# A change to a kernel

A Trainium2 kernel in raw Bass for eight cores. Each change is traced through the code before it is run; then its result is given, and at the end why.

## The inputs

From the reference program:

~~~python
D_MODEL = 1024
BATCH = 4
SEQ = 8192
DEPTH = 2
A_WIDTH = D_MODEL // 2
CONV_WIDTH = 3
B_WIDTH = D_MODEL // 2
POOL_WINDOWS = (2, 4, 8, 16)
B_GROUPS = len(POOL_WINDOWS)
B_GROUP_DIM = B_WIDTH // B_GROUPS
EVEN_IN = 4 * A_WIDTH + 2 * B_WIDTH
EVEN_MIX = A_WIDTH + B_WIDTH
C_WIDTH = D_MODEL
C_HEADS = 8
C_HEAD_DIM = C_WIDTH // C_HEADS
CHUNK = 128
ODD_IN = 3 * C_WIDTH
N_EVEN = (DEPTH + 1) // 2
N_ODD = DEPTH // 2
EPS = 1e-6
def setup_inputs(seed: int = 0) -> dict:
    key = jax.random.key(seed)
    ks = jax.random.split(key, 16)
    f32 = jnp.float32
    nrm = lambda k, shape, s: jax.random.normal(k, shape, f32) * s
    return {
        "x": nrm(ks[0], (BATCH, SEQ, D_MODEL), 1.0),
        "pre_norm": 1.0 + nrm(ks[1], (DEPTH, D_MODEL), 0.05),
        "post_norm": 1.0 + nrm(ks[2], (DEPTH, D_MODEL), 0.05),
        "even_w_in": nrm(ks[3], (N_EVEN, D_MODEL, EVEN_IN), D_MODEL ** -0.5),
        "even_conv_w": nrm(ks[4], (N_EVEN, CONV_WIDTH, A_WIDTH), CONV_WIDTH ** -0.5),
        "even_pool_w": nrm(ks[5], (N_EVEN, B_GROUPS, B_GROUP_DIM, B_GROUP_DIM), B_GROUP_DIM ** -0.5),
        "even_pool_scale": 1.0 + nrm(ks[6], (N_EVEN, B_WIDTH), 0.1),
        "even_w_out": nrm(ks[7], (N_EVEN, EVEN_MIX, D_MODEL), EVEN_MIX ** -0.5),
        "odd_w_in": nrm(ks[8], (N_ODD, D_MODEL, ODD_IN), D_MODEL ** -0.5),
        "odd_ln_g": 1.0 + nrm(ks[9], (N_ODD, C_WIDTH), 0.05),
        "odd_ln_b": nrm(ks[10], (N_ODD, C_WIDTH), 0.02),
        "odd_w_s": nrm(ks[11], (N_ODD, C_HEADS, CHUNK, CHUNK), CHUNK ** -0.5),
        "odd_b_s": 1.0 + nrm(ks[12], (N_ODD, C_HEADS, CHUNK), 0.1),
        "odd_w_out": nrm(ks[13], (N_ODD, C_WIDTH, D_MODEL), C_WIDTH ** -0.5),
    }
~~~

## The kernel

This version passes the check below. Parts that the changes do not touch are left out, as marked.

~~~python
import numpy as np
import concourse.bass as bass
import concourse.mybir as mybir
from concourse.bass_utils import run_bass_kernel_spmd
from contextlib import ExitStack
F32 = mybir.dt.float32
BF16 = mybir.dt.bfloat16
AF = mybir.ActivationFunctionType
ALU = mybir.AluOpType
NCORES = 8
D = 1024
T = 512
NT = 8
NB = 2 * NT
HAL = 16
EPS = 1e-6
NA = 120
NA2 = 384
RING = 6
def layer_of(k):
    return 0 if k < NT else 1
def _order():
# ... lines 23 to 28 left out
    st += [("w0", 0, n) for n in range(5, 9)]
    for k in range(NB):
        p, n = k - 1, k + 1
        last = n == NB
        def nxt(*kinds):
            return [] if last else [(kind, n, i) for kind, i in kinds]
        def prv(*kinds):
            return [] if p < 0 else [(kind, p, i) for kind, i in kinds]
# ... lines 37 to 41 left out
        if k == 1:
            head += [("ldr", 0, 0), ("ldr", 0, 1)]
        mid1 = prv(("st", 0), ("ldr", 2))
        mid2 = prv(("st", 1), ("ldr", 3))
        mid2 += [("ldr", k, 0), ("ldr", k, 1)] if k >= 1 else []
        if k + 2 < NB:
            mid2 += [("ldp", k + 2, 0), ("ldp", k + 2, 1)] if k >= 1 else []
        mid3 = prv(("st", 2))
# ... lines 50 to 53 left out
        if k == 1:
            head = [("ldr", 0, 0), ("ldr", 0, 1), ("ldp", 2, 0), ("ldp", 2, 1), ("ldp", 2, 2), ("ldp", 2, 3)]
        def out(u):
            return prv(("out", u), ("pvar", u))
# ... lines 58 to 96 left out
        else:
# ... lines 98 to 116 left out
            st += [("S", k, 7), ("H", k, 7), ("yh", k, 7)]
    k = NB - 1
    st += [("out", k - 1, 3), ("pvar", k - 1, 3), ("pst", k - 1, 3), ("st", k - 1, 3), ("ldr", k, 2), ("ldr", k, 3)]
    for u in range(4):
        st += [("out", k, u), ("pvar", k, u), ("pg", k, u), ("pst", k, u), ("st", k, u)]
    return st
ORDER = _order()
def _numbered(kinds):
    return {s: n + 1 for n, s in enumerate(s for s in ORDER if s[0] in kinds)}
def build_nc():
    TOK = NT * T
# ... lines 128 to 145 left out
    with es:
        def sb(name, shape, dtype):
            return es.enter_context(nc.sbuf_tensor(name, shape, dtype))
        def ps(name, shape, dtype):
            return es.enter_context(nc.psum_tensor(name, shape, dtype))
        def sem(name):
            return es.enter_context(nc.semaphore(name))
        Win = sb("Win", [128, 24, 8, 128], BF16)
        Wout0 = sb("Wout0", [128, 8, D], BF16)
        Wv = sb("Wv", [128, 8, D], BF16)
        Wout = [Wout0[:, :, :], Win[:, 16:24, :, :].rearrange("p s k n -> p (s k n)").rearrange(
            "p (k n) -> p k n", k=8)]
        hT = [sb(f"hT{i}", [128, 8, T], BF16) for i in range(2)]
        yT = [sb(f"yT{i}", [128, 8, T], BF16) for i in range(2)]
        hTh = sb("hTh", [128, 8, HAL], BF16)
        ring = [sb(f"ring{i}", [128, D], F32) for i in range(RING)]
        xs = [sb(f"xs{i}", [128, D], BF16) for i in range(4)]
        hbuf = [sb(f"hbuf{j}", [128, 2 + T], F32) for j in range(4)]
        xpbuf = [sb(f"xpbuf{j}", [128, HAL + T], F32) for j in range(4)]
        tmpa = [sb(f"tmpa{i}", [128, T], F32) for i in range(2)]
        tmps = [sb(f"tmps{i}", [128, T], F32) for i in range(2)]
        tmpc = [sb(f"tmpc{i}", [128, T], F32) for i in range(2)]
        tmpz = [sb(f"tmpz{i}", [128, T], F32) for i in range(2)]
        tmpw = [sb(f"tmpw{i}", [128, HAL + T], F32) for i in range(2)]
        tmpv, tmph = tmpa, tmps
        edge = sb("edge", [128, 4 * HAL], F32)
        vbuf = sb("vbuf", [128, 4, D], BF16)
        tmpo = [sb(f"tmpo{i}", [128, D], F32) for i in range(2)]
        gpo = sb("gpo_sb", [128, 2, D], F32)
        cst = sb("cstA", [128, NA], F32)
        cst2 = sb("cst2_sb", [128, NA2], F32)
        onesf = sb("onesf", [128, 128], F32)
        cterm = sb("cterm", [128, 8, 128], F32)
        wsT = sb("wsT_bf", [128, 8, 128], BF16)
        plw = sb("plw_bf", [128, 4, 128], BF16)
        identb = sb("identb", [128, 128], BF16)
        small = sb("small", [128, 346], F32)
        psG = [ps(f"psG{i}", [128, 2 * 512], F32) for i in range(3)]
        psO = ps("psO", [128, D], F32)
        s_cst, s_id, s_wst, s_bsb, s_plw, s_gpo = [
            sem(n) for n in ("cst_in", "ident_in", "wst_in", "bsb_in", "plw_in", "gpo_in")]
        s_ld = [sem(f"ring_in{i}") for i in range(RING)]
        s_st = [sem(f"stored{i}") for i in range(RING)]
        s_w0 = [sem(f"w0_{i}_in") for i in range(12)]
        s_wo = [sem(f"wout{i}_in") for i in range(2)]
        s_wv = sem("wv_in")
        s_wxp = [sem(f"wxp{j}_in") for j in range(4)]
        s_wz = [sem(f"wz{h}_in") for h in range(8)]
        s_ones, s_zero, s_rcnt, s_ident, s_masked, s_rows, s_cterm = [
            sem(n) for n in ("ones_done", "zeroed", "rcnt_done", "ident_done", "masked", "rowsums", "cterm_done")]
        p_tr, p_ch, p_ss, p_fold, p_v, p_sv, p_out = [
            sem(n) for n in ("pe_tr", "pe_chunk", "pe_ss", "pe_fold", "pe_v", "pe_sv", "pe_out")]
        a_table, a_sq, a_xs, a_fold, a_xa, a_za, a_xp, a_zp, a_vn, a_zh, a_po = [
            sem(n) for n in ("act_table", "act_sq", "act_xs", "act_fold", "act_xa", "act_za", "act_xp", "act_zp", "act_vn", "act_zh", "act_po")]
        d_var, d_xs, d_hT, d_halo, d_h, d_g, d_c1, d_c2, d_xh, d_sum, d_pool, d_edge, d_yb, d_bn, d_agg, d_lnv, \
            d_nm, d_sv, d_uz, d_pv, d_to, d_pg, d_tr, d_gm = [
                sem(n) for n in ("dve_var", "dve_xs", "dve_hT", "dve_halo", "dve_h", "dve_g", "dve_c1", "dve_c2",
                                 "dve_xh", "dve_sum", "dve_pool", "dve_edge", "dve_yb", "dve_bn", "dve_agg",
                                 "dve_lnv", "dve_nm", "dve_sv", "dve_uz", "dve_pv", "dve_to", "dve_pg", "dve_tr", "dve_gm")]
        g_r, g_c0, g_ya, g_lr, g_yh, g_pr, g_add = [
            sem(n) for n in ("pool_r", "pool_c0", "pool_ya", "pool_lr", "pool_yh", "pool_pr", "pool_add")]
        block = es.enter_context(nc.Block())
        cwc = lambda j, i: cst[:, 16 + j * 3 + i:17 + j * 3 + i]
        pscl = lambda j: cst[:, 28 + j:29 + j]
        lngc = lambda h: cst[:, 32 + h:33 + h]
        lnbc = lambda h: cst[:, 40 + h:41 + h]
        neghalf = lambda n: cst[:, 112:112 + n]
        rcnt = lambda g: small[:, 282 + g * 16:298 + g * 16]
        identf = cst2[:, 0:128]
        maskv = cst2[:, 128:256]
        blk = cst2[:, 256:384]
        wxp = Wv[:, 4:8, :]
        wm = Wv[:, 0:2, :].rearrange("p k n -> p (k n)").bitcast(F32)
        par = lambda k: max(k, 0) % 2
        col = lambda k, a, b: small[:, par(k) * 140 + a:par(k) * 140 + b]
        c_ss = lambda k, a, b: col(k, a, b)
        c_var = lambda k, a, b: col(k, 16 + a, 16 + b)
        c_r = lambda k, a, b: col(k, 32 + a, 32 + b)
        c_pss = lambda k, u: col(k, 48 + u, 49 + u)
        c_pv = lambda k, u: col(k, 52 + u, 53 + u)
        c_pr = lambda k, u: col(k, 56 + u, 57 + u)
        c_ln = lambda k, u, a, b: col(k, 60 + u * 20 + a, 60 + u * 20 + b)
        nSq, nVar, nPre, nTr, nA, nB, nV, nH, nS, nOut, nSt = [
            _numbered((kind,)) for kind in ("sq", "var", "pre", "tr", "A", "B", "V", "H", "S", "out", "st")]
        realA = {s: n + 1 for n, s in enumerate(s for s in ORDER if s[0] == "A" and s[1] >= 0)}
        realB = {s: n + 1 for n, s in enumerate(s for s in ORDER if s[0] == "B" and s[1] >= 0)}
        nXs = nSq
        vcols = lambda k, j: (0, 1) if k < 0 else (j, j + 1) if k == 0 else (8 * j, 8 * j + 8)
        var_of = lambda k, u: ("var", k, u if k == 0 else u // 2)
        parts = {"A": ("xa", "gc", "za", "gb"), "B": ("xp", "zp"), "fold": ("f0", "f1"), "V": ("v0", "v1"), "H": ("z", "u"),
                 "S": ("s",), "tr": ("t",), "ssum": ("q",), "setup1": ("r0", "r1")}
        units, nCh = [], {}
        for s in ORDER:
            for part in () if s[0] == "tr" and s[1] >= 1 else (("ha",) if s[0] == "A" and s[1] < 0 else ("xp",) if s[0] == "B" and s[1] < 0
                         else parts.get(s[0], ())):
                units.append((s, part))
                if s[0] in ("A", "B", "H"):
                    nCh[s, part] = len(nCh) + 1
        last_chunk = {k: max(n for (s, _), n in nCh.items() if s[1] == k) for k in range(NB)}
        number = {q: n for n, q in enumerate(units)}
        def bank(s, part):
            n = number[s, part] % 6
            return psG[n // 2][:, (n % 2) * 512:(n % 2 + 1) * 512]
        uses = [s for s in ORDER if s[0] in ("ldp", "ldr")]
        use = {s: n for n, s in enumerate(uses)}
        row = lambda kind, k, u: ring[use[kind, k, u] % RING]
        parts_of = lambda s: 4 if s[0] == "ldp" and s[1] >= 1 else 1
        loaded = lambda kind, k, u: (s_ld[use[kind, k, u] % RING], 16 * sum(
            parts_of(uses[n]) for n in range(use[kind, k, u] % RING, use[kind, k, u] + 1, RING)))
        stored, out_of = {}, [0] * RING
        for s in ORDER:
            if s[0] == "st":
                r = use["ldr", s[1], s[2]] % RING
                out_of[r] += 1
                stored[s] = (s_st[r], 16 * out_of[r])
        def pso(k, u):
            return psO[:, :] if k < NB - 1 or u == 3 else psG[u][:, :]
        @block.sync
        def _(e):
            e.dma_start(out=cst[:, :], in_=cst_d[:, :]).then_inc(s_cst, 16)
            e.dma_start(out=cst2[:, :], in_=cst2_d[:, :]).then_inc(s_id, 16)
            def ring_free(s):
                n = use[s] - RING
                if n < 0:
                    return
                kind, k, u = uses[n]
                if kind == "ldp":
                    e.wait_ge(a_xs, nPre["pre", k, u])
                    if k < 1:
                        e.wait_ge(d_xs, nPre["pre", k, u])
                else:
                    e.wait_ge(*stored["st", k, u])
            for s in ORDER:
                kind, k, u = s
                if kind in ("ldp", "ldr"):
                    ti = max(k, 0) % NT
                    rows = HAL if k < 0 else 128
                    src = xh_d if k < 0 else (x_d if layer_of(k) == 0 else x1_d)[ti * T + u * 128:ti * T + u * 128 + 128, :]
                    ring_free(s)
                    if layer_of(k) == 1:
                        e.wait_ge(*stored["st", k - NT, u])
                    if k == 1 and kind == "ldp" and u == 0:
                        e.wait_ge(s_w0[2], 16)
                    if k == 1 and kind == "ldp" and u == 2:
                        e.wait_ge(s_w0[4], 16)
                    if parts_of(s) == 1:
                        e.dma_start(out=row(kind, k, u)[0:rows, :], in_=src).then_inc(loaded(kind, k, u)[0], 16)
                    else:
                        for a in range(4):
                            e.dma_start(out=row(kind, k, u)[32 * a:32 * a + 32, :].rearrange("j (g e) -> j g e", g=4),
                                        in_=src[:, 256 * a:256 * a + 256].rearrange("(g j) e -> j g e", j=32)
                                        ).then_inc(loaded(kind, k, u)[0], 16)
                    if s == ("ldp", 1, 3):
                        e.dma_start(out=gpo[:, :, :], in_=gpo_d.rearrange("p (l d) -> p l d", l=2)).then_inc(s_gpo, 16)
                    if s == ("ldp", 2, 3):
                        e.dma_start(out=wm, in_=wst_d[:, :]).then_inc(s_wst, 16)
                        e.dma_start(out=cterm[:, :, :], in_=bsb_d.rearrange("p (h t) -> p h t", h=8)).then_inc(s_bsb, 16)
                elif kind == "st":
                    ti = k % NT
                    dst = (x1_d if layer_of(k) == 0 else out_d)[ti * T + u * 128:ti * T + u * 128 + 128, :]
                    if k < NB - 1:
                        e.wait_ge(g_add, nOut["out", k, u])
                    else:
                        e.wait_ge(d_to, nOut["out", k, u])
                    e.dma_start(out=dst, in_=row("ldr", k, u)[:, :]).then_inc(stored[s][0], 16)
            for r in range(RING):
                e.wait_ge(s_st[r], 16 * out_of[r])
        @block.tensor
        def _(e):
            def bank_free(s, part):
                n = number[s, part] - 6
                if n >= 0:
                    released(*units[n])
            def released(q, part):
                if part == "ha" or part == "gc":
                    e.wait_ge(d_h, nA[q])
                elif part == "xa":
                    e.wait_ge(a_xa, nA[q])
                elif part == "za":
                    e.wait_ge(a_za, realA[q])
                elif part == "gb":
                    e.wait_ge(d_g, realA[q])
                elif part == "xp":
                    e.wait_ge(a_xp, nB[q])
                elif part == "zp":
                    e.wait_ge(a_zp, realB[q])
                elif part == "f0":
                    e.wait_ge(a_fold, 2 * q[2] + 1)
                elif part == "f1":
                    e.wait_ge(a_fold, 2 * q[2] + 2)
                elif part == "v0":
                    e.wait_ge(a_vn, 2 * nV[q] - 1)
                elif part == "v1":
                    e.wait_ge(a_vn, 2 * nV[q])
                elif part == "z":
                    e.wait_ge(a_zh, nH[q])
                elif part == "u":
                    e.wait_ge(d_uz, nH[q])
                elif part == "s":
                    e.wait_ge(d_sv, nS[q])
                elif part == "t":
                    e.wait_ge(d_hT, nTr[q])
                elif part == "q":
                    e.wait_ge(d_var, nVar["var", q[1], q[2]])
                elif part == "r0":
                    e.wait_ge(s_cterm, 4)
                elif part == "r1":
                    e.wait_ge(s_cterm, 8)
            def chunk(slot, dst, rhs, ready=None):
                for dk in range(8):
                    if ready is not None:
                        rows_ready(ready, dk)
                    i = e.matmul(out=dst, lhsT=Win[:, slot, dk, :], rhs=rhs[:, dk, :], start=(dk == 0), stop=(dk == 7))
                return i
            def rows_ready(k, dk):
                if k > 0:
                    e.wait_ge(d_gm, 8 * (k - 1) + dk + 1)
                elif dk == 0:
                    e.wait_ge(d_hT, nTr["tr", 0, 3])
            e.wait_ge(s_ident, 1)
            for s in ORDER:
                kind, k, j = s
                if kind == "tr" and k < 1:
# ... lines 369 to 444 left out
                elif kind == "out":
                    l = layer_of(k)
                    if k == NB - 1 and j < 3:
                        for b in (2 * j, 2 * j + 1):
                            released(*units[max(n for n in range(len(units)) if n % 6 == b)])
                    elif nOut[s] > 1:
                        e.wait_ge(d_to, nOut["out", NB - 2, 3] if k == NB - 1 else nOut[s] - 1)
                    if l == 0:
                        e.wait_ge(g_ya, realA["A", k, 3])
                        e.wait_ge(d_yb, realB["B", k, 3])
                    else:
                        e.wait_ge(g_yh, nH["H", k, 7])
                    if k in (0, NT):
                        e.wait_ge(s_wo[l], 64)
# ... lines 459 to 465 left out
        def _(e):
            e.wait_ge(s_zero, 1)
            e.activation(out=small[:, 281:282], in_=small[:, 280:281], func=AF.Square).then_inc(a_table, 1)
            for s in ORDER:
# ... lines 470 to 487 left out
                elif kind == "pre":
                    rows = HAL if k < 0 else 128
                    e.wait_ge(g_r, nVar[var_of(k, j)])
                    xi = xs[(nXs["sq", k, j] - 1) % 4]
                    if k >= 1:
# ... lines 493 to 499 left out
                    e.activation(out=xi.rearrange("p (c a i) -> p a c i", c=8, a=4)[0:rows, 0:2],
                                 in_=row("ldp", k, j).rearrange("p (a c i) -> p a c i", a=4, c=8)[0:rows, 0:2],
                                 func=AF.Copy, scale=c_r(k, j, j + 1)[0:rows, :]).then_inc(a_xs, 1)
                elif kind == "fold":
                    for half in range(2):
                        e.wait_ge(p_fold, 2 * j + 1 + half)
                        e.activation(out=Win[:, 6 * j + 4, 4 * half:4 * half + 4, :].rearrange("p k n -> p (k n)"),
                                     in_=bank(s, f"f{half}"), func=AF.Copy).then_inc(a_fold, 1)
                elif kind == "A" and k < 0:
                    e.wait_ge(p_ch, nCh[s, "ha"])
                    if nA[s] > 2:
                        e.wait_ge(d_h, nA[s] - 2)
                    e.activation(out=tmpa[nA[s] % 2][:, 0:2], in_=bank(s, "ha")[:, HAL - 2:HAL],
                                 func=AF.Copy).then_inc(a_xa, 1)
                elif kind == "A":
                    e.wait_ge(p_ch, nCh[s, "xa"])
                    if nA[s] > 2:
                        e.wait_ge(d_h, nA[s] - 2)
                    e.activation(out=tmpa[nA[s] % 2][:, :], in_=bank(s, "xa"), func=AF.Copy).then_inc(a_xa, 1)
                    e.wait_ge(p_ch, nCh[s, "za"])
                    if realA[s] > 2:
                        e.wait_ge(g_ya, realA[s] - 2)
                    e.activation(out=tmps[realA[s] % 2][:, :], in_=bank(s, "za"), func=AF.Silu).then_inc(a_za, 1)
                elif kind == "B" and k < 0:
                    e.wait_ge(p_ch, nCh[s, "xp"])
                    e.activation(out=xpbuf[j][:, 0:HAL], in_=bank(s, "xp")[:, 0:HAL], func=AF.Copy).then_inc(a_xp, 1)
                elif kind == "B":
                    e.wait_ge(p_ch, nCh[s, "xp"])
                    if k > 0:
                        e.wait_ge(d_xh, realB["B", k - 1, j])
                    e.activation(out=xpbuf[j][:, HAL:HAL + T], in_=bank(s, "xp"), func=AF.Copy).then_inc(a_xp, 1)
                    e.wait_ge(p_ch, nCh[s, "zp"])
                    if realB[s] > 2:
                        e.wait_ge(d_yb, realB[s] - 2)
                    e.activation(out=tmpz[realB[s] % 2][:, :], in_=bank(s, "zp"), func=AF.Silu).then_inc(a_zp, 1)
                elif kind == "vn":
                    e.wait_ge(d_nm, nV["V", k, j])
                    if k > NT:
                        e.wait_ge(p_sv, nS["S", k - 1, 7])
                    for eh in range(2):
                        e.activation(out=vbuf[:, j, eh * 512:(eh + 1) * 512], in_=bank(("V", k, j), f"v{eh}"),
                                     func=AF.Identity, bias=c_ln(k, j, 16, 17),
                                     scale=c_ln(k, j, 15, 16)).then_inc(a_vn, 1)
                elif kind == "H":
                    e.wait_ge(p_ch, nCh[s, "z"])
                    if nH[s] > 2:
                        e.wait_ge(g_yh, nH[s] - 2)
                    else:
                        e.wait_ge(g_ya, len(realA))
                    e.activation(out=tmph[nH[s] % 2][:, :], in_=bank(s, "z"), func=AF.Silu).then_inc(a_zh, 1)
                elif kind == "out":
                    e.wait_ge(p_out, nOut[s])
                    if k == NB - 1:
                        e.activation(out=vbuf[:, j, :], in_=pso(k, j), func=AF.Square,
                                     accum_out=c_pss(k, j)).then_inc(a_po, 1)
                        continue
                    if nOut[s] > 2:
                        e.wait_ge(g_add, nOut[s] - 2)
                    e.activation(out=tmpo[nOut[s] % 2][:, :], in_=pso(k, j), func=AF.Square,
                                 accum_out=c_pss(k, j)).then_inc(a_po, 1)
        @block.vector
        def _(e):
            nSum = 0
            e.wait_ge(s_cst, 16)
            e.wait_ge(s_zero, 1)
            e.reciprocal(out=small[:, 282:346], in_=cst[:, 48:112]).then_inc(s_rcnt, 1)
            e.wait_ge(s_id, 16)
            e.tensor_copy(out=identb[:, :], in_=identf).then_inc(s_ident, 1)
            for s in ORDER:
                kind, k, j = s
                l = layer_of(k)
                if kind == "var":
                    lo, hi = vcols(k, j)
                    if k < 1:
                        e.wait_ge(a_sq, nSq["sq", k, hi - 1])
                        src = c_ss(k, lo, hi)
                    else:
                        e.wait_ge(p_ss, 2 * (k - 1) + j + 1)
                        src = bank(("ssum", k, j), "q")[:, 0:8]
                    e.tensor_scalar(out=c_var(k, lo, hi), in0=src, scalar1=1.0 / D, scalar2=EPS, op0=ALU.mult,
                                    op1=ALU.add).then_inc(d_var, 1)
                elif kind == "pre" and k < 1:
                    rows = HAL if k < 0 else 128
                    xi = xs[(nXs["sq", k, j] - 1) % 4]
                    e.wait_ge(g_r, nVar[var_of(k, j)])
                    e.tensor_scalar(out=xi.rearrange("p (c a i) -> p a c i", c=8, a=4)[0:rows, 2:4],
                                    in0=row("ldp", k, j).rearrange("p (a c i) -> p a c i", a=4, c=8)[0:rows, 2:4],
                                    scalar1=c_r(k, j, j + 1)[0:rows, :], scalar2=None, op0=ALU.mult).then_inc(d_xs, 1)
                elif kind == "tr" and k >= 1:
                    e.wait_ge(a_xs, nPre["pre", k, j])
                    if k >= 2 and j == 0:
                        e.wait_ge(p_ch, last_chunk[k - 2])
                    e.transpose(out=hT[par(k)][:, :, j * 128:(j + 1) * 128],
                                in_=xs[(nXs["sq", k, j] - 1) % 4].rearrange("p (c t) -> p c t", c=8)).then_inc(d_tr, 1)
                elif kind == "gm":
                    e.wait_ge(d_tr, 4 * k)
                    for c in range(8):
                        e.tensor_scalar(out=hT[par(k)][:, c, :], in0=hT[par(k)][:, c, :],
                                        scalar1=cst[:, l * 8 + c:l * 8 + c + 1], scalar2=None,
                                        op0=ALU.mult).then_inc(d_gm, 1)
                elif kind == "tr":
                    rows = HAL if k < 0 else 128
                    dst = hTh[:, :, :] if k < 0 else hT[par(k)][:, :, j * 128:j * 128 + rows]
                    e.wait_ge(p_tr, nTr[s])
                    src = bank(s, "t").bitcast(BF16)
                    e.tensor_tensor(out=dst, in0=src.rearrange("p (k t) -> p k t", k=8)[:, :, 0:rows],
                                    in1=cst[:, l * 8:(l + 1) * 8].unsqueeze(2).to_broadcast([128, 8, rows]),
                                    op=ALU.mult).then_inc(d_hT, 1)
                elif kind == "A" and k < 0:
                    e.wait_ge(a_xa, nA[s])
                    e.tensor_tensor(out=hbuf[j][:, 0:2], in0=bank(s, "ha")[:, 2 * HAL - 2:2 * HAL],
                                    in1=tmpa[nA[s] % 2][:, 0:2], op=ALU.mult).then_inc(d_h, 1)
                elif kind == "A":
                    b = realA[s] % 2
                    e.wait_ge(a_xa, nA[s])
                    e.wait_ge(p_ch, nCh[s, "gc"])
                    if k > 0:
                        e.wait_ge(g_c0, realA["A", k - 1, j])
                        e.wait_ge(d_c2, realA["A", k - 1, j])
                        e.wait_ge(d_halo, realA["A", k - 1, j])
# ... lines 620 to 625 left out
                elif kind == "conv":
                    a = ("A", k, j)
                    b = realA[a] % 2
                    e.wait_ge(g_c0, realA[a])
                    e.wait_ge(d_h, nA[a] if k > 0 else max(nA[a], nA["A", -1, j]))
                    e.scalar_tensor_tensor(out=tmpc[b][:, :], in0=hbuf[j][:, 1:1 + T], scalar=cwc(j, 1),
                                           in1=tmpc[b][:, :], op0=ALU.mult, op1=ALU.add).then_inc(d_c1, 1)
                    e.wait_ge(d_c1, realA[a])
                    e.scalar_tensor_tensor(out=tmpc[b][:, :], in0=hbuf[j][:, 2:2 + T], scalar=cwc(j, 2),
                                           in1=tmpc[b][:, :], op0=ALU.mult, op1=ALU.add).then_inc(d_c2, 1)
                    e.tensor_copy(out=hbuf[j][:, 0:2], in_=hbuf[j][:, T:T + 2]).then_inc(d_halo, 1)
                elif kind == "B" and k >= 0:
# ... lines 638 to 644 left out
                    while ws < w:
# ... lines 646 to 649 left out
                        e.tensor_tensor(out=dst[:, lo:hi], in0=src[:, lo:hi], in1=src[:, lo - ws:hi - ws],
                                        op=ALU.add).then_inc(d_sum, 1)
                        nSum += 1
                        src, ws, n = dst, 2 * ws, n + 1
# ... lines 654 to 670 left out
                    if k >= 2:
                        e.wait_ge(p_out, nOut["out", k - 2, 3])
                    e.scalar_tensor_tensor(out=yT[par(k)][:, 4 + j, :], in0=pooled, scalar=pscl(j), in1=tmpz[b][:, :],
                                           op0=ALU.mult, op1=ALU.mult).then_inc(d_yb, 1)
                elif kind == "V":
                    for eh in range(2):
                        e.wait_ge(p_v, 2 * nV[s] - 1 + eh)
                        e.bn_stats(out=c_ln(k, j, eh * 6, eh * 6 + 6), in_=bank(s, f"v{eh}")).then_inc(d_bn, 1)
                    e.wait_ge(d_bn, 2 * nV[s])
                    e.bn_aggr(out=c_ln(k, j, 12, 14), in_=c_ln(k, j, 0, 12)).then_inc(d_agg, 1)
                    e.wait_ge(d_agg, nV[s])
                    e.tensor_scalar(out=c_ln(k, j, 14, 15), in0=c_ln(k, j, 13, 14), scalar1=1.0, scalar2=EPS,
                                    op0=ALU.mult, op1=ALU.add).then_inc(d_lnv, 1)
                elif kind == "vn":
                    e.wait_ge(g_lr, nV["V", k, j])
                    e.scalar_tensor_tensor(out=c_ln(k, j, 16, 17), in0=c_ln(k, j, 12, 13), scalar=-1.0,
                                           in1=c_ln(k, j, 15, 16), op0=ALU.mult, op1=ALU.mult).then_inc(d_nm, 1)
                elif kind == "H":
                    b = nH[s] % 2
                    e.wait_ge(p_ch, nCh[s, "u"])
                    e.wait_ge(a_zh, nH[s])
                    e.tensor_tensor(out=tmph[b][:, :], in0=bank(s, "u"), in1=tmph[b][:, :],
                                    op=ALU.mult).then_inc(d_uz, 1)
                elif kind == "S":
                    b = nS[s] % 2
                    e.wait_ge(p_sv, nS[s])
                    if nS[s] == 1:
                        e.wait_ge(s_cterm, 8)
                    if nS[s] > 2:
                        e.wait_ge(g_yh, nS[s] - 2)
                    e.scalar_tensor_tensor(out=tmpv[b][:, :].rearrange("p (c t) -> p c t", c=4),
                                           in0=bank(s, "s").rearrange("p (c t) -> p c t", c=4), scalar=lngc(j),
                                           in1=cterm[:, j, :].unsqueeze(1).to_broadcast([128, 4, 128]), op0=ALU.mult,
                                           op1=ALU.add).then_inc(d_sv, 1)
                elif kind == "mask":
                    wmh = wm.rearrange("p (h t) -> p h t", h=8)
                    e.wait_ge(s_wst, 16)
                    e.tensor_tensor(out=wmh, in0=wmh, in1=maskv.unsqueeze(1).to_broadcast([128, 8, 128]),
                                    op=ALU.mult).then_inc(s_masked, 1)
                    e.wait_ge(s_masked, 1)
                    e.tensor_copy(out=wsT[:, :, :], in_=wmh).then_inc(s_masked, 1)
                elif kind == "setup2":
                    e.wait_ge(s_bsb, 16)
                    for h in range(8):
                        e.wait_ge(s_rows, 1 + h // 4)
                        rs = bank(("setup1", 2, 0), f"r{h // 4}")
                        e.scalar_tensor_tensor(out=cterm[:, h, :], in0=rs[:, (h % 4) * 128:(h % 4 + 1) * 128],
                                               scalar=lnbc(h), in1=cterm[:, h, :], op0=ALU.mult,
                                               op1=ALU.add).then_inc(s_cterm, 1)
                elif kind == "pvar":
                    n = nOut["out", k, j]
                    e.wait_ge(a_po, n)
                    e.tensor_scalar(out=c_pv(k, j), in0=c_pss(k, j), scalar1=1.0 / D, scalar2=EPS, op0=ALU.mult,
                                    op1=ALU.add).then_inc(d_pv, 1)
                elif kind == "pg":
                    n = nOut["out", k, j]
                    e.wait_ge(a_po, n)
                    if j < 2:
                        e.wait_ge(g_add, n - 2)
                    else:
                        e.wait_ge(d_to, n - 2)
                    e.tensor_tensor(out=tmpo[n % 2][:, :], in0=pso(k, j), in1=gpo[:, l, :],
                                    op=ALU.mult).then_inc(d_pg, 1)
                elif kind == "pst" and k == NB - 1:
                    n = nOut["out", k, j]
                    x_in = row("ldr", k, j)
                    e.wait_ge(*loaded("ldr", k, j))
                    e.wait_ge(d_pg, j + 1)
                    e.wait_ge(g_pr, n)
                    e.scalar_tensor_tensor(out=x_in[:, :], in0=tmpo[n % 2][:, :], scalar=c_pr(k, j), in1=x_in[:, :],
                                           op0=ALU.mult, op1=ALU.add).then_inc(d_to, 1)
                elif kind == "pst":
                    n = nOut["out", k, j]
                    e.wait_ge(g_pr, n)
                    if n == 1:
                        e.wait_ge(s_gpo, 16)
                    e.scalar_tensor_tensor(out=tmpo[n % 2][:, :], in0=pso(k, j), scalar=c_pr(k, j), in1=gpo[:, l, :],
                                           op0=ALU.mult, op1=ALU.mult).then_inc(d_to, 1)
        @block.gpsimd
        def _(e):
            e.memset(ap=small[:, 0:282], constant=0.0).then_inc(s_zero, 1)
            for s in ORDER:
                kind, k, j = s
                if kind == "w0":
                    n = j // 3 * 5 + 2 * (j % 3)
                    if j % 3 == 2:
                        e.dma_start(out=wxp[:, j // 3, :], in_=wxp_d[j // 3, :, :]).then_inc(s_wxp[j // 3], 16)
                        e.dma_start(out=Win[:, 2 * j + 1, :, :], in_=win0_d[n, :, :, :]).then_inc(s_w0[j], 16)
                    else:
                        e.dma_start(out=Win[:, 2 * j:2 * j + 2, :, :], in_=win0_d[n:n + 2, :, :, :].rearrange(
                            "s p k n -> p s k n")).then_inc(s_w0[j], 16)
                elif kind == "plw":
                    e.dma_start(out=plw[:, :, :], in_=plw_d[:, :, :]).then_inc(s_plw, 16)
                    e.memset(ap=onesf[:, :], constant=1.0).then_inc(s_ones, 1)
                elif kind == "var":
                    if k < 0:
                        e.wait_ge(s_cst, 16)
                    lo, hi = vcols(k, j)
                    e.wait_ge(d_var, nVar[s])
                    e.tensor_tensor(out=c_r(k, lo, hi), in0=c_var(k, lo, hi), in1=neghalf(hi - lo),
                                    op=ALU.pow).then_inc(g_r, 1)
                elif kind == "A" and k >= 0:
                    b = realA[s] % 2
                    e.wait_ge(d_h, nA[s] if k > 0 else max(nA[s], nA["A", -1, j]))
                    if realA[s] > 2:
                        e.wait_ge(g_ya, realA[s] - 2)
                    e.tensor_scalar(out=tmpc[b][:, :], in0=hbuf[j][:, 0:T], scalar1=cwc(j, 0), scalar2=0.0,
                                    op0=ALU.mult, op1=ALU.add).then_inc(g_c0, 1)
                elif kind == "conv":
                    n = realA["A", k, j]
                    e.wait_ge(d_c2, n)
                    e.wait_ge(d_g, n)
                    if k >= 2:
                        e.wait_ge(p_out, nOut["out", k - 2, 3])
                    e.tensor_tensor(out=yT[par(k)][:, j, :], in0=tmpc[n % 2][:, :], in1=tmps[n % 2][:, :],
                                    op=ALU.mult).then_inc(g_ya, 1)
                elif kind == "V":
                    e.wait_ge(d_lnv, nV[s])
                    e.tensor_tensor(out=c_ln(k, j, 15, 16), in0=c_ln(k, j, 14, 15), in1=neghalf(1),
                                    op=ALU.pow).then_inc(g_lr, 1)
                elif kind == "yh":
                    n = nH["H", k, j]
                    e.wait_ge(d_sv, n)
                    e.wait_ge(d_uz, n)
                    e.wait_ge(p_out, nOut["out", k - 2, 3])
                    e.tensor_tensor(out=yT[par(k)][:, j, :], in0=tmpv[n % 2][:, :], in1=tmph[n % 2][:, :],
                                    op=ALU.mult).then_inc(g_yh, 1)
                elif kind == "pvar":
                    n = nOut["out", k, j]
                    e.wait_ge(d_pv, n)
                    e.tensor_tensor(out=c_pr(k, j), in0=c_pv(k, j), in1=neghalf(1), op=ALU.pow).then_inc(g_pr, 1)
                elif kind == "pst" and k < NB - 1:
                    n = nOut["out", k, j]
                    x_in = row("ldr", k, j)
                    e.wait_ge(*loaded("ldr", k, j))
                    e.wait_ge(d_to, n)
                    e.tensor_tensor(out=x_in[:, :], in0=x_in[:, :], in1=tmpo[n % 2][:, :], op=ALU.add).then_inc(g_add, 1)
                elif kind == "wout0":
                    for q in range(4):
                        e.dma_start(out=Wout0[:, 2 * q:2 * q + 2, :],
                                    in_=wout_d[0][q * 256:(q + 1) * 256, :].rearrange(
                                        "(k p) n -> p k n", p=128)).then_inc(s_wo[0], 16)
                elif kind == "wv":
                    e.wait_ge(s_masked, 2)
                    e.wait_ge(s_rows, 2)
                    e.wait_ge(p_fold, 8)
                    for q in range(4):
                        e.dma_start(out=Wv[:, 2 * q:2 * q + 2, :],
                                    in_=winv_d[q * 256:(q + 1) * 256, :].rearrange(
                                        "(k p) n -> p k n", p=128)).then_inc(s_wv, 16)
                elif kind == "wuz":
                    q = ("A", k, j // 3) if j % 3 < 2 else ("B", k, j // 3)
                    e.wait_ge(p_ch, nCh[q, parts[q[0]][(2 * j + 1) % 6 % 4]])
                    e.dma_start(out=Win[:, 2 * j:2 * j + 2, :, :], in_=winz_d[2 * j:2 * j + 2, :, :, :].rearrange(
                        "s p k n -> p s k n")).then_inc(s_wz[j], 16)
                elif kind == "wout1":
                    e.wait_ge(p_ch, nCh[("B", NT - 1, 3), "zp"])
                    for q in range(4):
                        e.dma_start(out=Wout[1][:, 2 * q:2 * q + 2, :],
                                    in_=wout_d[1][q * 256:(q + 1) * 256, :].rearrange(
                                        "(k p) n -> p k n", p=128)).then_inc(s_wo[1], 16)
    return nc
def _host_consts(core, pre_norm, post_norm, conv_w, pool_scale, ln_g, ln_b):
    c = np.zeros((128, NA), np.float32)
    for l in range(2):
        c[:, l * 8:(l + 1) * 8] = pre_norm[l][PLACES].reshape(8, 128).T
    c[:, 16:28] = conv_w.reshape(3, 4, 128).transpose(2, 1, 0).reshape(128, 12)
    c[:, 28:32] = pool_scale.reshape(4, 128).T
    c[:, 32:40] = ln_g.reshape(8, 128).T
    c[:, 40:48] = ln_b.reshape(8, 128).T
    pos = np.arange(16)
    for g, w in enumerate((2, 4, 8, 16)):
        cnt = np.minimum(pos + 1, w) if core % 2 == 0 else np.full(16, w)
        c[:, 48 + g * 16:48 + (g + 1) * 16] = cnt.astype(np.float32)[None, :]
    c[:, 112:120] = -0.5
    return c
def _host_consts2():
    c = np.zeros((128, NA2), np.float32)
    c[:, 0:128] = np.eye(128, dtype=np.float32)
    s = np.arange(128)
    c[:, 128:256] = (s[:, None] <= s[None, :]).astype(np.float32)
    c[:, 256:384] = (s[:, None] % 32 == s[None, :] % 32).astype(np.float32)
    return c
def _chunks(w, order):
    c = w.reshape(8, 128, w.shape[1] // 128, 128).transpose(2, 1, 0, 3)
    return np.ascontiguousarray(c[order])
PLACES = np.arange(D).reshape(4, 8, 32).transpose(1, 0, 2).reshape(D)
_NC_CACHE = {}
def kernel(**inputs):
    a = {k: np.ascontiguousarray(np.asarray(v, dtype=np.float32)) for k, v in inputs.items()}
    xf = a["x"].reshape(-1, D)
    if "nc" not in _NC_CACHE:
        _NC_CACHE["nc"] = build_nc()
    nc = _NC_CACHE["nc"]
    TOK = NT * T
# ... lines 866 to 895 left out
~~~

## The check

Each version is built for the chip and then run in the instruction-level simulator with its race detector on. The run must end, and the outputs must be finite and agree with the reference within bounds. A version can fail by a data race, a semaphore race, a deadlock, NaN or inf, wrong values, a read of memory that it has not written, or a refusal by the build. The simulator fills memory that was never written with NaN and refuses most reads of bytes that still belong to an earlier tile.

## Change 1, to the kernel above

~~~diff
--- before.py
+++ after.py
@@ -202,8 +202,9 @@
                 sem(n) for n in ("dve_var", "dve_xs", "dve_hT", "dve_halo", "dve_h", "dve_g", "dve_c1", "dve_c2",
                                  "dve_xh", "dve_sum", "dve_pool", "dve_edge", "dve_yb", "dve_bn", "dve_agg",
                                  "dve_lnv", "dve_nm", "dve_sv", "dve_uz", "dve_pv", "dve_to", "dve_pg", "dve_tr", "dve_gm")]
-        g_r, g_c0, g_ya, g_lr, g_yh, g_pr, g_add = [
-            sem(n) for n in ("pool_r", "pool_c0", "pool_ya", "pool_lr", "pool_yh", "pool_pr", "pool_add")]
+        g_r, g_c0, g_ya, g_lr, g_yh, g_pr = [
+            sem(n) for n in ("pool_r", "pool_c0", "pool_ya", "pool_lr", "pool_yh", "pool_pr")]
+        s_add = [sem(f"added{i}") for i in range(RING)]
         block = es.enter_context(nc.Block())
         cwc = lambda j, i: cst[:, 16 + j * 3 + i:17 + j * 3 + i]
         pscl = lambda j: cst[:, 28 + j:29 + j]
@@ -258,6 +259,14 @@
                 r = use["ldr", s[1], s[2]] % RING
                 out_of[r] += 1
                 stored[s] = (s_st[r], 16 * out_of[r])
+        outs = [s for s in ORDER if s[0] == "out"]
+        sums, in_buffer = {}, [0] * RING
+        for s in outs:
+            if s[1] < NB - 1:
+                r = use["ldr", s[1], s[2]] % RING
+                in_buffer[r] += 1
+                sums[s[1:]] = (s_add[r], 16 * in_buffer[r])
+        added = lambda k, u: sums[k, u]
         def pso(k, u):
             return psO[:, :] if k < NB - 1 or u == 3 else psG[u][:, :]
         @block.sync
@@ -304,7 +313,7 @@
                     ti = k % NT
                     dst = (x1_d if layer_of(k) == 0 else out_d)[ti * T + u * 128:ti * T + u * 128 + 128, :]
                     if k < NB - 1:
-                        e.wait_ge(g_add, nOut["out", k, u])
+                        e.wait_ge(*added(k, u))
                     else:
                         e.wait_ge(d_to, nOut["out", k, u])
                     e.dma_start(out=dst, in_=row("ldr", k, u)[:, :]).then_inc(stored[s][0], 16)
@@ -554,7 +563,7 @@
                                      accum_out=c_pss(k, j)).then_inc(a_po, 1)
                         continue
                     if nOut[s] > 2:
-                        e.wait_ge(g_add, nOut[s] - 2)
+                        e.wait_ge(*added(*outs[nOut[s] - 3][1:]))
                     e.activation(out=tmpo[nOut[s] % 2][:, :], in_=pso(k, j), func=AF.Square,
                                  accum_out=c_pss(k, j)).then_inc(a_po, 1)
         @block.vector
@@ -726,7 +735,7 @@
                     n = nOut["out", k, j]
                     e.wait_ge(a_po, n)
                     if j < 2:
-                        e.wait_ge(g_add, n - 2)
+                        e.wait_ge(*added(*outs[n - 3][1:]))
                     else:
                         e.wait_ge(d_to, n - 2)
                     e.tensor_tensor(out=tmpo[n % 2][:, :], in0=pso(k, j), in1=gpo[:, l, :],
@@ -804,7 +813,7 @@
                     x_in = row("ldr", k, j)
                     e.wait_ge(*loaded("ldr", k, j))
                     e.wait_ge(d_to, n)
-                    e.tensor_tensor(out=x_in[:, :], in0=x_in[:, :], in1=tmpo[n % 2][:, :], op=ALU.add).then_inc(g_add, 1)
+                    e.dma_start(out=x_in[:, :], in_=tmpo[n % 2][:, :], accum_op=ALU.add).then_inc(added(k, j)[0], 16)
                 elif kind == "wout0":
                     for q in range(4):
                         e.dma_start(out=Wout0[:, 2 * q:2 * q + 2, :],
~~~

### Trace

**Step 1. Hunks in order.**
- Hunk 1: semaphore `g_add` goes; `s_add = [sem(f"added{i}") ...]` brings six, one per ring buffer.
- Hunk 2: new tables `outs`, `sums`, `in_buffer` and the lambda `added`. They use `use["ldr", ...] % RING` and hold (semaphore, 16 × count).
- Hunk 3: the sync queue's store of tiles k < 15 waits on `added(k, u)`.
- Hunk 4: ScalarE's `out` branch waits on `added` of the output two back before writing `tmpo`.
- Hunk 5: VectorE's `pg` for j < 2 does the same.
- Hunk 6: GpSimd's `tensor_tensor` add into `x_in` becomes an accumulating DMA from `tmpo[n % 2]` into the ring row, +16.

**Step 2. Is any use of the old name left?** Printed uses of `g_add` were the sync store, ScalarE `out`, VectorE `pg` and GpSimd `pst`. All four are replaced. The left-out ranges are declared untouched and cannot be read here. The semaphore count: 6 constant loads, 12 ring, 12 w0, 2 wo, 1 wv, 4 wxp, 8 wz, 7 setup, 7 `p_`, 11 `a_`, 24 `d_`, 6 `g_` and 6 new make 106.

**Step 3. Is the new instruction legal?** `e.dma_start(out=x_in[:, :], in_=tmpo[n % 2][:, :], accum_op=ALU.add)` is issued on `gpsimd`. The Trainium skill's DMA page ties per-element accumulate to the software descriptor path, that is, to GpSimd, and lists addition among the operations inline in a DMA engine. Both operands are SBUF, [128, 1024] F32: `ring` is `[128, D], F32` and `tmpo` is `[128, D], F32`. There is no cast, no PSUM, no repeated destination element and no partition step outside dim 0. Each row is one 4096-byte run, so descriptors are few. The completion increment is 16. Nothing here asks for a refusal. The spelling of the keyword itself is not something the printed kernel shows elsewhere.

**Step 4. Indices of `outs`.** `nOut` numbers the `out` steps from 1 in ORDER, and `outs` lists the same steps from 0. So output number m sits at `outs[m - 1]`, and `outs[nOut[s] - 3]` is number n − 2.
- First trip: n = 3 gives `outs[0]`, tile 0, u 0. For n = 1, 2 there is no wait and `tmpo` has no earlier DMA reader.
- Middle: n = 31 is (7, 2), and `outs[28]` is number 29, (7, 0).
- Last on ScalarE before `continue`: n = 60 is (14, 3), and `outs[57]` is (14, 1).
- `pg` at k = 15: j = 0 has n = 61, so `outs[58]` = (14, 2); j = 1 has n = 62, so `outs[59]` = (14, 3).

All keys have k < 15, so they exist in `sums`; no KeyError arises.

**Step 5. `tmpo` overwritten while the DMA reads it?** For output n the DMA reads `tmpo[n % 2]` after issue, and it may run long after GpSimd has moved on. The next writer of that half is output n + 2: ScalarE's Square, behind `added` of n, whose full 16 arrives only when all 16 engines have landed. VectorE's `pst` of n + 2 then writes the same half after `e.wait_ge(g_pr, n)` with its own n + 2. That chain runs g_pr ← d_pv ← a_po n + 2 ← ScalarE's wait. At k = 15 ScalarE writes `vbuf` instead, so the chain breaks; there `pg` j = 0 (half 1, after 59) and j = 1 (half 0, after 60) hold their own waits on (14, 2) and (14, 3). For j = 2, 3 the predecessor is VectorE's `pst`, covered by `d_to` n − 2. Each write of `tmpo` thus follows the DMA that reads the old bytes.

**Step 6. Does the DMA read finished data?** GpSimd runs `e.wait_ge(*loaded("ldr", k, j))` and `e.wait_ge(d_to, n)` just before issue. `d_to` is incremented by the VectorE `pst` that writes `tmpo[n % 2]`, attached to that instruction, so the source is complete. `loaded` is the full count for the row, so the destination's initial value is there too.

**Step 7. Does the accumulate overlap another access to the row?** The DMA page warns that an accumulate holds nothing between its read and its write. Around a row (k, u):
- before: the load, waited for in full;
- after: the store, now behind `e.wait_ge(*added(k, u))`, the full count of that buffer;
- then reuse: `ring_free` waits `stored["st", k, u]` before the next load into the slot.

At k = 15 the row is changed by VectorE, not by an accumulate, and its load follows the slot's previous store. The row has one accessor at a time.

**Step 8. Can one semaphore have two DMAs in flight?** `s_add[r]` serves one buffer. Take r with counts 16, 32. The second accumulate into r needs its own `ldr`, which follows the slot's previous use chain back to the store of the first, which waited for 16. So the 16 increments of the second cannot start before the value is 16. A single shared semaphore would have let two DMAs fill each other's counts; the split by buffer avoids that. `in_buffer` counts in `out` order while the DMAs are issued in `pst` order; the tail prints `out` then `pst` (14, 3), though most of `_order` is left out. For one buffer the load-store chain fixes the sequence if outputs run in tile and u order.

**Step 9. What did the cumulative `g_add` give that one buffer's count does not?** `g_add ≥ n − 2` implied every earlier add. For `tmpo` only n − 2 matters on that half, with n − 4 ordered by the earlier wait of n − 2. Column reuse of `c_pss` comes two tiles later; ScalarE's wait on n − 2 still implies `d_to` n − 2, since the DMA was issued behind it, and VectorE's `pvar` of eight outputs back precedes that in VectorE order. The tail's `e.wait_ge(s_st[r], 16 * out_of[r])` covers all stores, and each store covers its accumulate.

**Step 10. Deadlock and neighbours.** GpSimd waits for the same two conditions as before and no longer executes the add. A DMA does not wait on semaphores, so once issued it is held by no semaphore. ScalarE and sync wait for the same events under new names, only later. The following Pool steps (`yh`, `pvar`, weight loads) touch neither the row nor `tmpo`. No new cycle appears. The arithmetic is still `x + tmpo` in F32.

**Step 11. Weighing.** The riskiest access is the asynchronous DMA read of `tmpo` against the next Square; `e.wait_ge(*added(*outs[nOut[s] - 3][1:]))` closes it, with the twin in `pg` for the last tile. What remains open is the builder's reception of the accumulate argument and the hidden order in `_order`. The forecast is that the version passes.

Verdict before the run: it passes the check (chance of passing: 85 in 100).

### Result

The version passed the check. It also gave the right result on a Trainium2 chip.

## Why change 1 passed

A near version failed with a semaphore race:

~~~text
SemaphoreRace: Pool (I-10167) increments semaphore 200:pool_add from 16 to 32 and is not ordered after SP (I-106)'s wait for it >= 16, which can be met by Pool (I-10156) (incremented it to 16) and also by this update: on hardware the wait may pass after either.
~~~

From that version to this one (the hunks that bear on the fault; 2 others are left out):

~~~diff
--- before.py
+++ after.py
@@ -259,4 +260,12 @@
                 out_of[r] += 1
                 stored[s] = (s_st[r], 16 * out_of[r])
+        outs = [s for s in ORDER if s[0] == "out"]
+        sums, in_buffer = {}, [0] * RING
+        for s in outs:
+            if s[1] < NB - 1:
+                r = use["ldr", s[1], s[2]] % RING
+                in_buffer[r] += 1
+                sums[s[1:]] = (s_add[r], 16 * in_buffer[r])
+        added = lambda k, u: sums[k, u]
         def pso(k, u):
             return psO[:, :] if k < NB - 1 or u == 3 else psG[u][:, :]
@@ -305,5 +314,5 @@
                     dst = (x1_d if layer_of(k) == 0 else out_d)[ti * T + u * 128:ti * T + u * 128 + 128, :]
                     if k < NB - 1:
-                        e.wait_ge(g_add, 16 * nOut["out", k, u])
+                        e.wait_ge(*added(k, u))
                     else:
                         e.wait_ge(d_to, nOut["out", k, u])
@@ -555,5 +564,5 @@
                         continue
                     if nOut[s] > 2:
-                        e.wait_ge(g_add, 16 * (nOut[s] - 2))
+                        e.wait_ge(*added(*outs[nOut[s] - 3][1:]))
                     e.activation(out=tmpo[nOut[s] % 2][:, :], in_=pso(k, j), func=AF.Square,
                                  accum_out=c_pss(k, j)).then_inc(a_po, 1)
@@ -805,5 +814,5 @@
                     e.wait_ge(*loaded("ldr", k, j))
                     e.wait_ge(d_to, n)
-                    e.dma_start(out=x_in[:, :], in_=tmpo[n % 2][:, :], accum_op=ALU.add).then_inc(g_add, 16)
+                    e.dma_start(out=x_in[:, :], in_=tmpo[n % 2][:, :], accum_op=ALU.add).then_inc(added(k, j)[0], 16)
                 elif kind == "wout0":
                     for q in range(4):
~~~

The add is now a DMA that GpSimd issues and leaves running, so the weak point is what each wait on its completion proves. The rule, from the Trainium skill's DMA page: two DMAs in flight on one semaphore can fill each other's count, so each in-flight buffer needs its own.

The near version put every accumulate on `g_add` and had the store wait for `16 * nOut["out", k, u]`. Its message shows this: SP's wait for 16 can be met by Pool I-10156 or I-10167, which took the count to 16 and from 16 to 32, so they are the first two accumulates. Nothing holds the second back until the first has landed: ScalarE waits only `if nOut[s] > 2`, and `pst` waits for the row's load and `d_to` n, not for an earlier accumulate.

Here `sums[s[1:]] = (s_add[r], 16 * in_buffer[r])` gives each ring buffer its own count. Rows (0, 0) and (0, 1) are loaded by adjacent `ldr` steps, so their buffers differ. A second accumulate on one semaphore follows `loaded`, whose DMA follows `ring_free`'s `e.wait_ge(*stored["st", k, u])`, and that store followed `e.wait_ge(*added(k, u))`. The next Square into the same half of `tmpo` waits on the count of output n − 2.

The trace in hindsight. The forecast was right. Step 8 decided it: the load and store chain keeps two accumulates from being in flight on one semaphore, and it named the shared-semaphore fault that the near version's run shows.

Recounted: 106 semaphores; n = 31 is (7, 2); `outs[57]` is (14, 1); `outs[58]` and `outs[59]` are (14, 2) and (14, 3); one row is 4096 bytes.

Step 8 rested partly on the left-out order of `out` and `pst` steps, and step 2 on untouched left-out lines. The pass settles those for this program, along with step 3's doubt about the spelling of `accum_op`. The chip run also gave the right result.

To carry over. When a compute add becomes an accumulating DMA, check whether two such DMAs can be in flight on one semaphore. If so, and a wait counts only one of them, give each buffer its own count, and trace that the buffer's reuse waits for the full count.
